# A change to a kernel

A Trainium2 kernel in raw Bass. Each change is traced through the code before it is run; then its result is given, and at the end why.

## The inputs

From the reference program:

~~~python
D_MODEL = 1024
BATCH = 1
SEQ = 1024
DEPTH = 1
GRID_W = 64
CTX_LEN = 256
N_MOD = 6
EPS = 1e-6
RW_HEAD_DIM = 64
RW_HEADS = (D_MODEL // 2) // RW_HEAD_DIM
RW_WIDTH = RW_HEADS * RW_HEAD_DIM
RW_DECAY_LORA = 64
RW_AAA_LORA = 64
RW_GATE_LORA = 128
RW_GN_EPS = 1e-5 * RW_HEAD_DIM
CONV_K = 3
HG_KEY_DIM = 64
HG_VAL_DIM = 64
HG_HEADS = (D_MODEL // 2) // HG_VAL_DIM
HG_KWIDTH = HG_HEADS * HG_KEY_DIM
HG_VWIDTH = HG_HEADS * HG_VAL_DIM
HG_CHUNK = 32
D_MIX = RW_WIDTH + HG_VWIDTH
IN_SPLITS = (RW_WIDTH, RW_WIDTH, RW_WIDTH, 2 * RW_DECAY_LORA, 2 * RW_AAA_LORA, RW_GATE_LORA,
             HG_KWIDTH, HG_KWIDTH, HG_KWIDTH, HG_VWIDTH, HG_VWIDTH)
P_IN = sum(IN_SPLITS)
N_EXPERTS = 64
N_GROUPS = 8
TOPK_GROUPS = 4
TOP_K = 8
D_EXPERT = D_MODEL // 4
D_SHARED = D_MODEL // 4
ROUTE_SCALE = 2.5
MOE_BLOCK = 256
CONV_WIDTH = 4
MIX_WIDTH = 2 * D_MODEL
ATT_HEAD_DIM = 64
ATT_WIDTH = MIX_WIDTH // 4
ATT_HEADS = ATT_WIDTH // ATT_HEAD_DIM
Q_BLOCK = 128
SSD_HEAD_DIM = 64
def setup_inputs(seed=0):
    out = dict(first_inputs(seed))
    for name, value in second_inputs(seed + 1).items():
        if name != "x":
            out[name + "_2"] = value
    return out
def setup_inputs(seed=0):
    import zlib
    import numpy as np
    out = dict(_drawn_inputs(seed))
    spreads = {}
    factors = {'rw_lnx_g': 2.978,
     'rw_lnx_b': 5.606,
     'hg_norm_g': 2.914,
     'q_norm_g_2': 8.0,
     'k_norm_g_2': 8.0,
     'ssd_conv_b_2': 3.518,
     'lru_b_a_2': 63.082,
     'lru_b_x_2': 29.348}
    for name, (base, spread) in spreads.items():
        noise = np.random.default_rng([zlib.crc32(name.encode()), seed]).standard_normal(out[name].shape)
        drawn = base * np.exp(spread * noise) if base else spread * noise
        out[name] = jnp.asarray(drawn.astype(out[name].dtype))
    for name, factor in factors.items():
        out[name] = (out[name] * factor).astype(out[name].dtype)
    return out
~~~

## The kernel

This version passes the check below. Parts that the changes do not touch are left out, as marked.

~~~python
from contextlib import ExitStack
import concourse.bass as bass
from concourse import mybir
import numpy as np
F32 = mybir.dt.float32
F32R = mybir.dt.float32r
I32 = mybir.dt.int32
U32 = mybir.dt.uint32
ALU = mybir.AluOpType
ACT = mybir.ActivationFunctionType
AX = mybir.AxisListType
P = 128
BANK = 512
D = 1024
KD = D // P
SEQ = 1024
# ... lines 17 to 20 left out
HEAD = 64
# ... lines 22 to 28 left out
HG_CHUNK = 32
HG_CHUNKS = TOK // HG_CHUNK
TILES = TOK // P
LAT_TILES = SEQ // P
# ... lines 33 to 39 left out
N_EXPERTS = 64
N_GROUPS = 8
TOPK_GROUPS = 4
TOP_K = 8
# ... lines 44 to 46 left out
SSD_WIDTH = SSD_HEADS * HEAD
# ... lines 48 to 62 left out
def steps(eng, n, unroll, body):
    if n >= 2 * unroll:
# ... lines 65 to 67 left out
        done = n // unroll * unroll
    else:
        done = 0
    for s in range(done, n):
        body(s, s % unroll, s // unroll)
class Stage:
    def __init__(self, nc, name):
        self.nc, self.name, self.ctx, self.sems = nc, name, ExitStack(), []
    def __enter__(self):
        self.ctx.__enter__()
        self.ctx.enter_context(self.nc.allow_non_contiguous_dma(reason="columns of small parameters"))
# ... lines 79 to 81 left out
    def sb(self, name, shape, dt=F32):
        return self.ctx.enter_context(self.nc.sbuf_tensor(f"{self.name}_{name}", shape, dt))
    def psum(self, name, shape):
        return self.ctx.enter_context(self.nc.psum_tensor(f"{self.name}_{name}", shape, F32))
    def sem(self, name):
        self.sems.append(self.ctx.enter_context(self.nc.semaphore(f"{self.name}_{name}")))
# ... lines 88 to 97 left out
def build_constants(nc, ctx):
    def sb(name, shape):
        return ctx.enter_context(nc.sbuf_tensor(name, shape, F32))
# ... lines 101 to 103 left out
        "eye": sb("eye", [P, HEAD]),
        "rw_mask": sb("rw_mask", [P, 8, 4, HEAD]),
# ... lines 106 to 109 left out
    with Stage(nc, "consts") as st:
        block = st.block()
        @block.gpsimd
        def _(pool):
# ... lines 114 to 130 left out
            for half in range(2):
                rows = slice(half * HEAD, (half + 1) * HEAD)
# ... lines 133 to 137 left out
            for d in range(2):
# ... lines 139 to 141 left out
                for half in range(2):
                    rows = slice(half * HEAD, (half + 1) * HEAD)
# ... lines 144 to 205 left out
def norm_columns(nc, consts, name, sources, params, dst, keep=None, tiles=None):
    with Stage(nc, name) as st:
# ... lines 208 to 221 left out
        def each(eng, body):
            done = 0
# ... lines 224 to 303 left out
        waits = full + (1 if rest else 0)
# ... lines 305 to 373 left out
def rwkv_prepare(nc, consts, proj, par, rw):
    with Stage(nc, "rwprep") as st:
# ... lines 376 to 395 left out
        gate = st.sb("gate", [P, SEQ])
# ... lines 397 to 460 left out
        def _(pe):
            pe.wait_ge(sig_gd, 1)
            def body(i, u, r):
# ... lines 464 to 470 left out
                for d in range(2):
                    rows = slice(d * HEAD, (d + 1) * HEAD)
# ... lines 473 to 622 left out
def last_of(ap, n):
    return ap.rearrange("p (h o) -> p h o", o=1).broadcast_to([ap.shape[0], ap.shape[1], n])
class Counts:
    def __init__(self, units, steps_of):
        self.at = {}
# ... lines 628 to 630 left out
    def wait(self, eng, sem, n, name):
        if n >= 0:
            eng.wait_ge(sem, self.at[n, name])
def rwkv_mix(nc, consts, rw, par, mix):
    PAIRS = TILES // 2
    UNITS = 2 * PAIRS
# ... lines 637 to 642 stand in the diff
        src = each("src", [P, 2, 5, 2, 2 * P])
        tot = each("tot", [P, 2, 8])
        az = each("az", [P, 8, P])
        bT, kT, vT = each("bT", [P, 4, P]), each("kT", [P, 4, P]), each("vT", [P, 4, P])
        at, cb, bkT, ck = (each(n, [P, 8, HEAD]) for n in ("at", "cb", "bkT", "ck"))
        T, TT, W = (each(n, [P, 8, HEAD]) for n in ("T", "TT", "W"))
        X = each("X", [P, 3, 8, HEAD])
# ... lines 650 to 663 left out
        products, by_vector, by_scalar, by_pool = ([st.sem(f"{n}{u}") for u in range(2)]
                                                   for n in ("products", "by_vector", "by_scalar", "by_pool"))
        LOADS = 10 + 2
        def latent(n):
            return n % PAIRS > 0
        def last(n):
            return n % PAIRS == PAIRS - 1
# ... lines 671 to 688 stand in the diff
        def dve_steps(n):
            out = ["tb", "at", "cb", "bk", "ck"]
            for l in range(1, LEVELS + 1):
                out += [f"w{l}", f"tt{l}"]
            out += ["wup", "m", "n", "c0"] + (["q"] if latent(n) else []) + ["c1", "c2"]
# ... lines 694 to 700 stand in the diff
            return out + (["y"] if second(n) else []) + (["gate"] if last(n) else [])
        PE, DV, AC, PO = (Counts(UNITS, f) for f in (pe_steps, dve_steps, act_steps, pool_steps))
        order = [(n, p) for n in range(UNITS) for p in slots(n)]
# ... lines 704 to 712 left out
        def first_tile(n, d):
            j = n % PAIRS
            return 2 * j if d == 0 else (TILES - 2 * j if j else 0)
# ... lines 716 to 726 stand in the diff
            sp.dma_start(lnx[:, 0, :], column(par["lnx_g"])).then_inc(once, 16)
            sp.dma_start(lnx[:, 1, :], column(par["lnx_b"])).then_inc(once, 16)
            for n in range(UNITS):
                z = n % 2
                for u in range(2):
                    PE.wait(sp, products[u], n - 2, "prodk")
                    DV.wait(sp, by_vector[u], n - 2, "c2" if last(n - 2) else "c3")
                    rows = slice(group(n, u) * P, (group(n, u) + 1) * P)
                    for d in range(2):
                        tk = slice(first_tile(n, d) * P, first_tile(n, d) * P + 2 * P)
                        for j, name in enumerate(("a", "r", "b", "k")):
                            sp.dma_start(src[u][:, z, j, d, :], rw[name][d, rows, tk]).then_inc(loaded[u][z], 16)
                        sp.dma_start(src[u][:, z, 4, d, :], rw["v"][rows, tk]).then_inc(loaded[u][z], 16)
                        ch = slice(first_tile(n, d) * 2, first_tile(n, d) * 2 + 4)
                        sp.dma_start(tot[u][:, z, 4 * d:4 * d + 4], rw["tot"][d, rows, ch]).then_inc(loaded[u][z], 16)
                    if n % PAIRS == 2:
                        if n > PAIRS:
                            sp.wait_ge(stored[u], 16)
                        for j, name in enumerate(("bonus", "gate")):
                            sp.dma_start(bg[u][:, j, :], rw[name][rows, :]).then_inc(bg_loaded[u], 16)
                if n == PAIRS + 1 or n == UNITS - 1:
                    g = 0 if n == PAIRS + 1 else 1
                    for u in range(2):
                        PO.wait(sp, by_pool[u], (g + 1) * PAIRS - 1, "gate")
                        r = slice((2 * u + g) * P, (2 * u + g + 1) * P)
                        sp.dma_start(mix[r, :], res[u][:, :]).then_inc(stored[u], 16)
            for u in range(2):
# ... lines 754 to 764 stand in the diff
                            to = (k % per_bank) * n_col
                            op = nc.tensor.matmul(b[half(c), bank + k // per_bank, to:to + n_col], lhs[half(c), k, :],
                                                  rhs[half(c), k, :], start=True, stop=True)
                    return op
                if p == "turn":
                    pe.wait_ge(loaded[u][z], (n // 2 + 1) * (16 * LOADS))
                    for j, name in ((0, "ta"), (2, "tb"), (3, "tk"), (4, "tv")):
                        if j == 0:
                            DV.wait(pe, by_vector[u], n - 1, "norm" if last(n - 1) else "y" if latent(n - 1) else "c3")
                            if last(n - 1):
                                AC.wait(pe, by_scalar[u], n - 1, "back")
                        bank = (0, 0, 1, 2, 3)[j]
# ... lines 777 to 780 left out
                elif p in ("prodb", "prodk"):
                    j, bank = (2, 0) if p == "prodb" else (3, 2)
                    if p == "prodb":
                        AC.wait(pe, by_scalar[u], n, "ta")
                        DV.wait(pe, by_vector[u], n, "tb")
                    else:
                        AC.wait(pe, by_scalar[u], n, "tv")
                    for e in range(4):
                        for c in range(2):
                            tk = slice((e % 2) * P + c * HEAD, (e % 2) * P + (c + 1) * HEAD)
                            for h in range(2):
                                op = nc.tensor.matmul(b[half(c), bank + h, e * P:(e + 1) * P], x[half(h), j, e // 2, tk],
                                                      x[half(h), 0:2, e // 2, tk], start=True, stop=True)
                    op.then_inc(products[u], 1)
# ... lines 795 to 827 stand in the diff
                    diag(1, TT[u], az[u], P, 4).then_inc(products[u], 1)
                elif p == "mn":
# ... lines 830 to 841 stand in the diff
                            op = nc.tensor.matmul(to, kT[u][half(c), e, half(h)], vT[u][half(c), e, half(h)],
# ... lines 843 to 860 stand in the diff
                    op.then_inc(products[u], 1)
                elif p[0] == "c":
                    s = int(p[1])
                    DV.wait(pe, by_vector[u], n, f"c{s - 1}" if s else "n")
                    for d in range(2):
                        t, c = chunk_of(s, d)
                        for h in range(2):
                            op = nc.tensor.matmul(b[half(h), 1, (2 * s + d) * HEAD:(2 * s + d + 1) * HEAD],
                                                  m[u][half(h), c, 2 * d + t, :], S[u][half(h), z, s, d, :], start=True, stop=True)
                    op.then_inc(products[u], 1)
                elif p == "inter":
                    DV.wait(pe, by_vector[u], n, "c2")
                    AC.wait(pe, by_scalar[u], n, "y")
# ... lines 874 to 880 left out
                    op.then_inc(products[u], 1)
                elif p == "back":
                    DV.wait(pe, by_vector[u], n, "norm")
                    for t in range(LAT_TILES):
                        op = nc.tensor.transpose(b[:, t // 4, (t % 4) * P:(t % 4 + 1) * P], yacc[u][:, t, :], consts["ident"][:, :])
                    op.then_inc(products[u], 1)
            interleaved(body)
        @block.scalar
        def _(act):
            act.wait_ge(once, 32)
            def body(n, p, u, b):
                def to(out, in_, name):
# ... lines 893 to 905 stand in the diff
                    PE.wait(act, products[u], n, p)
                    nc.scalar.copy(yi[u][:].rearrange("p h e t -> p (h e t)"), b[:, 0, :]).then_inc(by_scalar[u], 1)
                elif p == "square":
                    DV.wait(act, by_vector[u], n, "mean")
                    PO.wait(act, by_pool[u], n - PAIRS, "gate")
                    if n > PAIRS:
                        act.wait_ge(stored[u], 16)
                    nc.scalar.activation(res[u][:, :], yacc[u][:].rearrange("p t k -> p (t k)"), ACT.Square)\
                        .then_inc(by_scalar[u], 1)
                elif p == "root":
                    DV.wait(act, by_vector[u], n, "var")
                    nc.scalar.activation(stat[u][:, 2, :], stat[u][:, 1, :], ACT.Sqrt).then_inc(by_scalar[u], 1)
                elif p == "back":
                    PE.wait(act, products[u], n, "back")
# ... lines 920 to 923 left out
                    op.then_inc(by_scalar[u], 1)
            interleaved(body)
        @block.vector
        def _(dve):
            def body(n, p, u, b):
                z = n % 2
# ... lines 930 to 938 stand in the diff
                        PE.wait(dve, products[u], n - 2, "inter")
                        nc.vector.memset(S[u][:, z, 0], 0.0)
                    PE.wait(dve, products[u], n, "tb")
                    nc.vector.tensor_copy(bT[u][:].rearrange("t e k -> t (e k)"), b[:, 1, :]).then_inc(by_vector[u], 1)
                elif p == "prodb":
                    masked(at, 0, 0, MASK_AFTER, "prodb", "at")
                    masked(cb, 0, 1, MASK_FROM, "prodb", "cb")
                elif p == "prodk":
                    masked(bkT, 2, 0, MASK_AFTER, "prodk", "bk")
# ... lines 948 to 958 stand in the diff
                elif p == "mn":
                    PE.wait(dve, products[u], n, p)
                    nc.vector.tensor_tensor(
                        m[u][:], b[:, 1:3, 0:4 * HEAD].rearrange("p c (e t) -> p c e t", e=4),
                        eye8.rearrange("p (c e) t -> p c e t", c=2), ALU.add).then_inc(by_vector[u], 1)
                    nc.vector.tensor_tensor(
                        nn[u][:], b[:, 1:3, 4 * HEAD:].rearrange("p c (e t) -> p c e t", e=4),
                        tot[u][:, z].rearrange("p (e c o) -> p c e o", e=4, o=1).broadcast_to([P, 2, 4, HEAD]),
                        ALU.mult).then_inc(by_vector[u], 1)
                elif p == "query":
                    PE.wait(dve, products[u], n, p)
                    nc.vector.tensor_tensor(
                        q[u][:], x[:, 1].rearrange("p d (t c k) -> p c (d t) k", t=2, c=2),
                        b[:, 2:4, 0:4 * HEAD].rearrange("p c (e t) -> p c e t", e=4), ALU.add).then_inc(by_vector[u], 1)
# ... lines 973 to 1002 left out
                elif p == "var":
                    AC.wait(dve, by_scalar[u], n, "square")
                    nc.vector.tensor_reduce(stat[u][:, 1, :], res[u][:, :].rearrange("p (t v) -> p t v", v=HEAD), AX.X, ALU.add)
                    dve.drain()
                    nc.vector.tensor_scalar(stat[u][:, 1, :], stat[u][:, 1, :], 1.0 / HEAD, RW_GN_EPS, ALU.mult, ALU.add)\
                        .then_inc(by_vector[u], 1)
                elif p == "norm":
                    AC.wait(dve, by_scalar[u], n, "root")
                    nc.vector.reciprocal(stat[u][:, 3, :], stat[u][:, 2, :])
                    dve.drain()
                    nc.vector.tensor_tensor(heads(yacc[u][:]), heads(yacc[u][:]), last_of(stat[u][:, 3, :], HEAD), ALU.mult)\
                        .then_inc(by_vector[u], 1)
            interleaved(body)
        @block.gpsimd
        def _(pool):
# ... lines 1018 to 1028 stand in the diff
                        level(X[u][:, l % 3], l).then_inc(by_pool[u], 1)
                elif p in ("w1", "w2"):
                    l = int(p[1]) + 3
                    PE.wait(pool, products[u], n, p)
                    level(X[u][:, l % 3], l).then_inc(by_pool[u], 1)
                elif p == "intra" and second(n):
                    AC.wait(pool, by_scalar[u], n, "y")
                    DV.wait(pool, by_vector[u], n - 1, "y")
# ... lines 1037 to 1166 left out
def hgrn_scan(nc, consts, proj, hg):
    NC = P // HG_CHUNK
    with Stage(nc, "hgscan") as st:
        def pair(name, shape):
# ... lines 1171 to 1201 left out
        def _(sp):
            def body(n, r, d, t, out, nxt):
                tk = bass.ds(t * P, P)
# ... lines 1205 to 1215 left out
        def _(pe):
# ... lines 1217 to 1228 left out
            def body(n, r, d, t, out, nxt):
                pe.wait_ge(copied, n + 1)
                pe.wait_ge(o_used, n + 2)
                for c in range(NC):
                    w = quarter(d, c)
                    rows = slice(w * HG_CHUNK, (w + 1) * HG_CHUNK)
# ... lines 1235 to 1284 left out
        def _(dve):
# ... lines 1286 to 1296 left out
            def body(n, r, d, t, out, nxt):
# ... lines 1298 to 1311 left out
                if out:
                    for c in range(NC):
                        w = quarter(d, c)
                        rows = slice(w * HG_CHUNK, (w + 1) * HG_CHUNK)
# ... lines 1316 to 1400 left out
def linear_tokens(nc, name, act, w, resid, out, gain=None):
    K = w.shape[0]
    KT = K // P
    with Stage(nc, name) as st:
# ... lines 1405 to 1415 left out
        products, used = st.sem("products"), st.sem("used")
# ... lines 1417 to 1472 left out
def route(nc, h2, router_w, router_b, gates, chosen):
    GE = N_EXPERTS // N_GROUPS
    with Stage(nc, "route") as st:
# ... lines 1476 to 1485 left out
        once, products, scored, used = st.sem("once"), st.sem("products"), st.sem("scored"), st.sem("used")
# ... lines 1487 to 1556 left out
def shared_expert(nc, consts, h2, acc, wg, wu, wdn, gates, chosen, tb, table):
    MT = D_EXPERT // P
    NE = N_EXPERTS
    T8 = LAT_TILES
    OWN = (SUBS + P - 1) // P
    LANE_BITS, BLOCK_BITS, GROUP_BITS = (n.bit_length() - 1 for n in (LANES, P, PER_BLOCK))
    with Stage(nc, "shared") as st:
# ... lines 1564 to 1567 left out
        before = st.sb("before", [P, P])
# ... lines 1569 to 1577 left out
        slot = st.sb("slot", [P, 3, T8, TOP_K])
        slot_i = st.sb("slot_i", [P, 2, T8, TOP_K], I32)
        to = st.sb("to", [P, T8 * TOP_K], U32)
        rows = st.sb("rows", [P, T8, TOP_K, 4])
# ... lines 1582 to 1584 left out
        loaded, gu_ready, sg_ready, hid_ready, y_ready, y_used = (
            st.sem(n) for n in ("loaded", "gu_ready", "sg_ready", "hid_ready", "y_ready", "y_used"))
        iotas, below_made, counted, own_made, turned, empty_sent, rows_made, rows_sent, fetched = (
            st.sem(n) for n in ("iotas", "below_made", "counted", "own_made", "turned", "empty_sent", "rows_made", "rows_sent",
                                "fetched"))
        sent = tb["sent"]
        st.sems.append(sent)
        block = st.block()
        PARTS = MT * (SEQ // BANK)
        DOWN = LAT_TILES * (D // BANK)
        @block.sync
        def _(sp):
            for j, src in enumerate((wg, wu)):
# ... lines 1598 to 1601 left out
            sp.wait_ge(rows_sent, 1)
            sp.dma_start(tb["slots"][:, 0:BLOCKS, :], table.rearrange("(p j) c -> p j c", p=P)).then_inc(fetched, 16)
            sp.wait_ge(fetched, 16)
        @block.gpsimd
        def _(pool):
            nc.gpsimd.iota(tok[:, :], [[P, T8]], base=0, channel_multiplier=1, allow_small_or_imprecise_dtypes=True)
# ... lines 1608 to 1610 left out
            nc.gpsimd.iota(empty[:, :, 1], [[0, BLOCKS]], base=SEQ * TOP_K, channel_multiplier=1,
                           allow_small_or_imprecise_dtypes=True).then_inc(iotas, 1)
            pool.wait_ge(empty_sent, 16)
            pool.wait_ge(rows_made, 1)
# ... lines 1615 to 1620 stand in the diff
            pool.sem_inc(rows_sent, 1)
        @block.tensor
        def _(pe):
            pe.wait_ge(below_made, 1)
            nc.tensor.matmul(pd[:, 0, :], consts["ones"][:, :], below[:, 0:T8, :].rearrange("p t e -> p (t e)"),
                             start=True, stop=False)
            nc.tensor.matmul(pd[:, 0, :], before[:, :], chosen[:].rearrange("p t e -> p (t e)"), start=False, stop=True)
            nc.tensor.matmul(pd[:, 1, 0:NE], consts["ones"][:, :], below[:, T8, :], start=True, stop=True)\
# ... lines 1629 to 1708 left out
            nc.vector.tensor_copy(tb["done"][0:1, :], cnt_i[0:1, 1, :])
# ... lines 1710 to 1746 left out
def routed_experts(nc, consts, yn, scale, bias, tb, routed, results):
    NB = BLOCKS
    MT = D_EXPERT // P
    WS = 4
    BS = 4
# ... lines 1752 to 1758 stand in the diff
        xT = st.sb("xT", [P, 2, KD, P])
        sg = st.sb("sg", [P, D_EXPERT])
        hid = st.sb("hid", [P, D_EXPERT])
# ... lines 1762 to 1766 left out
        p_y = st.psum("p_y", [P, 2, BANK])
        loaded = [st.sem(f"loaded{w}") for w in range(WS)]
        gathered = [st.sem(f"gathered{u}") for u in range(2)]
        scattered = [st.sem(f"scattered{u}") for u in range(2)]
        idx_made, x_turned, xT_made, gu_ready, sg_made, hid_made, h_turned, hT_made, y_ready, y_made = (
            st.sem(n) for n in ("idx_made", "x_turned", "xT_made", "gu_ready", "sg_made", "hid_made", "h_turned", "hT_made",
# ... lines 1773 to 1783 left out
        def uses(r, b):
            return r * (BS // 2) + (b // 2 + 1)
# ... lines 1786 to 1803 left out
        def _(pool):
            def gather(j, b, r):
                pool.wait_ge(idx_made, j + 1)
                if not isinstance(j, int) or j >= 2:
                    pool.wait_ge(x_turned, j - 1)
                pool.sem_inc(gather_turn, 1)
                nc.gpsimd.indirect_dma_start(xg[:, b % 2, :], None, yn, bass.IndirectOffsetOnAxis(ap=idx[b][:, :], axis=0))\
                    .then_inc(gathered[b % 2], 16)
            def scatter(j, b, r):
                pool.wait_ge(y_made, j + 1)
                if not isinstance(j, int) or j >= 1:
                    pool.wait_ge(scattered[(b - 1) % 2], 16 * uses(r + (b - 1) // BS, (b - 1) % BS))
                pool.sem_inc(scatter_turn, 1)
                nc.gpsimd.indirect_dma_start(results, bass.IndirectOffsetOnAxis(ap=yidx[b % 2][:, :], axis=0),
                                             y[:, b % 2, :], None).then_inc(scattered[b % 2], 16)
# ... lines 1819 to 1827 stand in the diff
                pool.wait_ge(scattered[u], 16 * (NB // 2))
                pool.wait_ge(gathered[u], 16 * (NB // 2 + 2 - u))
        @block.tensor
        def _(pe):
            def turn(j, b, r):
                pe.wait_ge(gathered[b % 2], 16 * uses(r, b))
                if not isinstance(j, int) or j >= 1:
# ... lines 1835 to 1875 left out
        def _(act):
# ... lines 1877 to 1883 left out
            def body(j, b, r):
                columns(j + 1, b + 1)
                act.wait_ge(gu_ready, j + 1)
                if not isinstance(j, int) or j >= 1:
                    act.wait_ge(hid_made, j)
                nc.scalar.activation(sg[:, :], p_gu[:, 0:D_EXPERT], ACT.Silu).then_inc(sg_made, 1)
                act.wait_ge(h_turned, j + 1)
                nc.scalar.copy(hT[:].rearrange("p m t -> p (m t)"), p_h[:, 0:MT * P]).then_inc(hT_made, 1)
            turns(act, body)
# ... lines 1893 to 1918 stand in the diff
    with Stage(nc, "sum") as st:
        part = st.sb("part", [P, 2, TOP_K, D])
# ... lines 1921 to 1923 left out
        HALF = TOP_K // 2
        @block.sync
        def _(sp):
            for t in range(LAT_TILES):
                if t >= 2:
                    sp.wait_ge(summed, t - 1)
                sp.dma_start(part[:, t % 2], results[0:TOP_K * SEQ, :].rearrange("(r t) d -> t r d", r=TOP_K)
# ... lines 1931 to 1996 left out
def modulated_norm(nc, consts, name, sources, norm_g, mods, shift_at, dst, keep=None, tiles=None):
# ... lines 1998 to 2015 left out
def first_block(nc, consts, i, s):
# ... lines 2017 to 2019 left out
    with nc.sbuf_tensor("hT", [P, KD, TOK], F32) as hT:
# ... lines 2021 to 2033 left out
def moe_block(nc, consts, i, s):
    mods, x1 = s["mods"], s["x1"]
    with ExitStack() as ctx:
        def sb(name, shape, dt=F32):
            return ctx.enter_context(nc.sbuf_tensor("moe_" + name, shape, dt))
        acc = sb("acc", [P, LAT_TILES, D])
        scale, bias = sb("scale", [P, 2, KD]), sb("bias", [P, 2, KD])
        tb = {"slots": sb("slots", [P, BLOCKS + 4, 4]), "owner": sb("owner", [1, SUBS], I32),
              "done": sb("done", [1, N_EXPERTS], I32), "sent": ctx.enter_context(nc.semaphore("rows_sent"))}
        with nc.sbuf_tensor("h2", [P, KD, SEQ], F32) as h2, \
                nc.sbuf_tensor("gates", [P, LAT_TILES, N_EXPERTS], F32) as gates, \
                nc.sbuf_tensor("chosen", [P, LAT_TILES, N_EXPERTS], F32) as chosen:
            modulated_norm(nc, consts, "norm2", [(x1, 0, 0)], i["norm2_g"][0], mods, 3 * D, h2, s["yn"], (scale, bias))
            route(nc, h2, i["router_w"][0], i["router_b"][0], gates, chosen)
            shared_expert(nc, consts, h2, acc, i["sh_w_gate"][0], i["sh_w_up"][0], i["sh_w_down"][0], gates, chosen, tb,
                          s["table"])
        routed_experts(nc, consts, s["yn"], scale, bias, tb,
# ... lines 2051 to 2168 left out
def attention(nc, consts, proj, at, out):
    KA = HEAD + 2
    NT = LAT_TILES
    with Stage(nc, "attn") as st:
# ... lines 2173 to 2178 left out
        after = st.sb("after", [P, P])
# ... lines 2180 to 2257 left out
        def _(dve):
# ... lines 2259 to 2263 left out
            def top(h, u, t):
                dve.wait_ge(logits, h * NT + (t + 1))
                diag = ps[:, t % 2, t * P:(t + 1) * P]
# ... lines 2267 to 2408 left out
def ssd_scan(nc, consts, proj, par, sd, mix):
    XT, G, HG = SSD_WIDTH // P, SSD_GROUPS, SSD_HEADS // SSD_GROUPS
    with Stage(nc, "ssd") as st:
# ... lines 2412 to 2425 left out
        L = st.sb("L", [P, SSD_HEADS, P])
        s = st.sb("s", [P, SSD_WIDTH])
        y = st.sb("y", [P, SSD_WIDTH])
        t1 = st.sb("t1", [P, SSD_WIDTH])
# ... lines 2430 to 2449 left out
        def _(sp):
            sp.dma_start(dskip[:, :], par["d"].rearrange("(o e) -> o e", o=1).broadcast_to([P, SSD_HEADS])).then_inc(once, 16)
            sp.dma_start(ng[:, :], column(par["norm_g"])).then_inc(once, 16)
            def body(i, u, r):
                tk = bass.ds(i * P, P)
# ... lines 2455 to 2551 left out
        def _(pool):
            def body(i, u, r):
                pool.wait_ge(L_made, i + 1)
                pool.wait_ge(cb_made, i + 1)
                for g in range(G):
                    part = L[:, g * HG:(g + 1) * HG, :]
# ... lines 2558 to 2611 left out
def rglru(nc, proj, par, mix):
    with Stage(nc, "lru") as st:
# ... lines 2614 to 2627 left out
        once, loaded, conv_made, lam_abs, gates_ready, i_made, th_made, root_made, z_made, sent, used = (
# ... lines 2629 to 2721 left out
def second_block(nc, consts, i, s, out):
    h, proj, mix = s["h"], s["proj2"], s["mix2"]
    with nc.sbuf_tensor("uT", [P, KD, SEQ], F32) as uT:
# ... lines 2725 to 2742 left out
        return nc.dram_tensor(name, shape, F32, kind="Internal").ap()
# ... lines 2744 to 2761 left out
        consts = build_constants(nc, ctx)
# ... lines 2763 to 2770 left out
_OUTS = [((1, SEQ, D), "float32")]
def kernel(**inputs):
# ... lines 2773 to 2782 left out
    shape, dtype = _OUTS[0]
# ... lines 2784 to 2787 left out
~~~

## The check

Each version is built for the chip and then run in the instruction-level simulator with its race detector on. The run must end, and the outputs must be finite and agree with the reference within bounds. A version can fail by a data race, a semaphore race, a deadlock, NaN or inf, wrong values, a read of memory that it has not written, or a refusal by the build. The simulator fills memory that was never written with NaN and refuses most reads of bytes that still belong to an earlier tile.

## Change 1, to the kernel above

~~~diff
--- before.py
+++ after.py
@@ -637,6 +637,7 @@
     MASK_AFTER, MASK_FROM, MASK_LEVEL = 0, 1, 2
     LEVELS = 5
     OFFSET = 11
+    SWAPPED = [(2, 3), (1, 3), (2, 3), (1, 3), (2, 3), ()]
     with Stage(nc, "rwmix") as st:
         def each(name, shape):
             return [st.sb(f"{name}{u}", shape) for u in range(2)]
@@ -671,18 +672,18 @@
         def second(n):
             return n % PAIRS > PAIRS // 2
         def slots(n):
-            out = ["turn", "prodb", "prodk", "t0"]
+            out = ["turn", "prodb", "prodk", "t0", "zed"]
             for l in range(1, LEVELS + 1):
-                out += [f"w{l}", f"t{l}"] + (["zed"] if l == 1 else [])
+                out += [f"w{l}", f"t{l}"]
             out += ["wup", "mn"] + (["intra"] if latent(n) else []) + ["c0"] + (["query"] if latent(n) else []) + ["c1", "c2"]
             out += ["c3"] if not last(n) else []
             out += ["inter"] if latent(n) else []
             out += ["mean", "square", "var", "root", "norm", "back", "gate"] if last(n) else []
             return out
         def pe_steps(n):
-            out = ["ta", "tb", "tk", "tv", "prodb", "prodk", "t0"]
+            out = ["ta", "tb", "tk", "tv", "prodb", "prodk", "t0", "zed"]
             for l in range(1, LEVELS + 1):
-                out += [f"w{l}"] + ([f"t{l}"] if l < LEVELS else []) + [f"tt{l}"] + (["zed"] if l == 1 else [])
+                out += [f"w{l}"] + ([f"t{l}"] if l < LEVELS else []) + [f"tt{l}"]
             out += ["wup", "mn"] + (["intra"] if latent(n) else []) + ["c0"] + (["query"] if latent(n) else []) + ["c1", "c2"]
             out += ["c3"] if not last(n) else []
             return out + (["inter"] if latent(n) else []) + (["back"] if last(n) else [])
@@ -694,7 +695,7 @@
             out += ["c3"] if not last(n) else []
             return out + (["y"] if latent(n) else []) + (["mean", "var", "norm"] if last(n) else [])
         def act_steps(n):
-            out = ["ta", "tk", "tv", "t0", "t1", "zed"] + [f"t{l}" for l in range(2, LEVELS)]
+            out = ["ta", "tk", "tv", "t0", "zed"] + [f"t{l}" for l in range(1, LEVELS)]
             return out + ["wup"] + (["y"] if latent(n) else []) + (["square", "root", "back"] if last(n) else [])
         def pool_steps(n):
             out = ["tt"] + [f"x{l}" for l in range(1, LEVELS + 1)]
@@ -716,11 +717,24 @@
         def chunk_of(step, d):
             return (step // 2, step % 2) if d == 0 else (1 - step // 2, 1 - step % 2)
         def combos(ap):
-            return ap.rearrange("p (h e) t -> p h e t", h=2)
-        def mask(k):
-            return consts["rw_mask"][:, k].rearrange("p (o e) t -> p o e t", o=1).broadcast_to([P, 2, 4, HEAD])
-        def quads(ap):
-            return ap.rearrange("p (h e t) -> p h e t", h=2, e=4)
+            return ap.rearrange("p (e h) t -> p e h t", h=2)
+        def mask(k, rows=slice(0, P), es=slice(0, 4)):
+            v = consts["rw_mask"][rows, k, es].rearrange("p e (o t) -> p e o t", o=1)
+            return v.broadcast_to([v.shape[0], v.shape[1], 2, HEAD])
+        def half(c):
+            return slice(c * HEAD, (c + 1) * HEAD)
+        def crosses(l):
+            return tuple(sorted(set(SWAPPED[l - 1]) ^ set(SWAPPED[l])))
+        def by_bank(across):
+            return list(zip([e for e in range(4) if e not in across], across))
+        def part(es):
+            step = es[1] - es[0]
+            return slice(es[0], es[1] + 1, step)
+        def pair_of_banks(b, bank):
+            return b[:, bank:bank + 2, 0:4 * HEAD].rearrange("p f (i t) -> p f i t", i=2)
+        def sides(tile, across):
+            pattern = {(2, 3): "p (f i x) -> p f i x", (1, 3): "p (i f x) -> p f i x"}[across]
+            return tile[:].rearrange("p k t -> p (k t)").rearrange(pattern, i=2, f=2)
         eye8 = over(consts["eye"][:, :], 8)
         @block.sync
         def _(sp):
@@ -754,11 +768,20 @@
                 sp.wait_ge(stored[u], 32)
         @block.tensor
         def _(pe):
-            def half(c):
-                return slice(c * HEAD, (c + 1) * HEAD)
             def body(n, p, u, b):
                 z = n % 2
                 x = src[u][:, z]
+                def crossed(bank, lhs, rhs, at_other, across):
+                    for i, pair in enumerate(by_bank(across)):
+                        for h in range(2):
+                            for f, e in enumerate(pair):
+                                for c in range(2):
+                                    at = 1 - c if e in at_other else c
+                                    k, to = 2 * e + h, (2 * i + h) * HEAD
+                                    op = nc.tensor.matmul(b[half(1 - at if f else at), bank + f, to:to + HEAD],
+                                                          lhs[half(at), k, :], rhs[half(at), k, :] if rhs is not None else
+                                                          consts["eye"][half(at), :], start=True, stop=True)
+                    return op
                 def diag(bank, lhs, rhs, n_col=HEAD, per_bank=8):
                     for k in range(8):
                         for c in range(2):
@@ -795,33 +818,28 @@
                 elif p == "t0":
                     PO.wait(pe, by_pool[u], n, "tt")
                     DV.wait(pe, by_vector[u], n, "cb")
+                    crossed(0, TT[u], None, SWAPPED[0], SWAPPED[0]).then_inc(products[u], 1)
+                elif p == "zed":
+                    DV.wait(pe, by_vector[u], n, "ck")
                     for k in range(8):
+                        h, e = k % 2, k // 2
                         for c in range(2):
-                            op = nc.tensor.matmul(b[half(c), 0, k * HEAD:(k + 1) * HEAD], TT[u][half(c), k, :],
-                                                  consts["eye"][half(c), :], start=True, stop=True)
-                    op.then_inc(products[u], 1)
-                elif p == "zed":
-                    DV.wait(pe, by_vector[u], n, "bk")
-                    AC.wait(pe, by_scalar[u], n, "t0")
-                    for k in range(8):
-                        h, e = k // 4, k % 4
-                        for c in range(2):
-                            op = nc.tensor.matmul(b[half(c), 0, k * HEAD:(k + 1) * HEAD], bkT[u][half(c), k, :],
+                            op = nc.tensor.matmul(b[half(c), 2, k * HEAD:(k + 1) * HEAD], bkT[u][half(c), k, :],
                                                   vT[u][half(c), e, half(h)], start=True, stop=True)
                     op.then_inc(products[u], 1)
                 elif p[0] == "w" and p != "wup":
                     l = int(p[1])
                     PO.wait(pe, by_pool[u], n, f"x{l}")
                     AC.wait(pe, by_scalar[u], n, f"t{l - 1}")
-                    if l == 1:
-                        DV.wait(pe, by_vector[u], n, "ck")
-                    diag(1, X[u][:, l % 3], T[u]).then_inc(products[u], 1)
+                    crossed(0, X[u][:, l % 3], T[u], (), SWAPPED[l - 1]).then_inc(products[u], 1)
                 elif p[0] == "t":
                     l = int(p[1])
                     DV.wait(pe, by_vector[u], n, f"w{l}")
                     if l < LEVELS:
-                        diag(2, TT[u], W[u]).then_inc(products[u], 1)
-                    diag(3, W[u], TT[u]).then_inc(products[u], 1)
+                        crossed(0, TT[u], W[u], SWAPPED[l - 1], SWAPPED[l - 1]).then_inc(products[u], 1)
+                    if l == 1:
+                        AC.wait(pe, by_scalar[u], n, "zed")
+                    crossed(2, W[u], TT[u], SWAPPED[l - 1], crosses(l)).then_inc(products[u], 1)
                 elif p == "wup":
                     DV.wait(pe, by_vector[u], n, f"tt{LEVELS}")
                     AC.wait(pe, by_scalar[u], n, f"t{LEVELS - 1}")
@@ -830,12 +848,12 @@
                     DV.wait(pe, by_vector[u], n, "wup")
                     AC.wait(pe, by_scalar[u], n, "wup")
                     for k in range(8):
-                        h, e = k // 4, k % 4
+                        h, e = k % 2, k // 2
                         for c in range(2):
                             nc.tensor.matmul(b[half(h), 1 + c, e * HEAD:(e + 1) * HEAD], wu[u][half(c), k, 0:HEAD],
                                              bT[u][half(c), e, half(h)], start=True, stop=True)
                     for k in range(8):
-                        h, e = k // 4, k % 4
+                        h, e = k % 2, k // 2
                         for c in range(2):
                             to = b[half(h), 1 + c, (4 + e) * HEAD:(5 + e) * HEAD]
                             nc.tensor.matmul(to, bT[u][half(c), e, half(h)], wu[u][half(c), k, HEAD:P], start=True, stop=False)
@@ -843,18 +861,17 @@
                                                   start=False, stop=True)
                     op.then_inc(products[u], 1)
                 elif p == "intra":
-                    AC.wait(pe, by_scalar[u], n, "zed")
                     for k in range(8):
-                        h, e = k // 4, k % 4
+                        h, e = k % 2, k // 2
                         for c in range(2):
-                            to = b[half(c), 0, k * HEAD:(k + 1) * HEAD]
+                            to = b[half(c), 0, (4 * h + e) * HEAD:(4 * h + e + 1) * HEAD]
                             nc.tensor.matmul(to, cb[u][half(c), k, :], wu[u][half(c), k, HEAD:P], start=True, stop=False)
                             op = nc.tensor.matmul(to, ck[u][half(c), k, :], vT[u][half(c), e, half(h)], start=False, stop=True)
                     op.then_inc(products[u], 1)
                 elif p == "query":
                     DV.wait(pe, by_vector[u], n, "n")
                     for k in range(8):
-                        h, e = k // 4, k % 4
+                        h, e = k % 2, k // 2
                         for c in range(2):
                             op = nc.tensor.matmul(b[half(h), 2 + c, e * HEAD:(e + 1) * HEAD], wu[u][half(c), k, 0:HEAD],
                                                   cb[u][half(c), k, :], start=True, stop=True)
@@ -893,13 +910,14 @@
                     PE.wait(act, products[u], n, name)
                     nc.scalar.copy(out, in_).then_inc(by_scalar[u], 1)
                 if p == "turn":
-                    to(combos(az[u][:, :, 0:HEAD]), b[:, 0, :].rearrange("t (e h k) -> t h e k", e=4, h=2), "ta")
+                    to(az[u][:, :, 0:HEAD], b[:, 0, :].rearrange("t (k i) -> t k i", k=8), "ta")
                     to(kT[u][:].rearrange("t e k -> t (e k)"), b[:, 2, :], "tk")
                     to(vT[u][:].rearrange("t e k -> t (e k)"), b[:, 3, :], "tv")
                 elif p in ("t0", "t1", "t2", "t3", "t4"):
-                    to(T[u][:].rearrange("p k t -> p (k t)"), b[:, 0 if p == "t0" else 2, :], p)
+                    l = max(int(p[1]), 1)
+                    to(sides(T[u], SWAPPED[l - 1]), pair_of_banks(b, 0), p)
                 elif p == "zed":
-                    to(az[u][:, :, HEAD:P], b[:, 0, :].rearrange("p (k t) -> p k t", k=8), p)
+                    to(az[u][:, :, HEAD:P], b[:, 2, :].rearrange("p (k t) -> p k t", k=8), p)
                 elif p == "wup":
                     to(wu[u][:, 0:4, :].rearrange("p k t -> p (k t)"), b[:, 1, :], p)
                 elif p == "intra":
@@ -930,9 +948,9 @@
                 x = src[u][:, z]
                 def heads(ap):
                     return ap.rearrange("p t (h v) -> p (t h) v", h=2)
-                def masked(out, bank, part, k, step, name):
+                def masked(out, bank, side, k, step, name):
                     PE.wait(dve, products[u], n, step)
-                    v = b[:, bank:bank + 2, :].rearrange("p h (e j t) -> p h e j t", e=4, j=2)[:, :, :, part, :]
+                    v = b[:, bank:bank + 2, :].rearrange("p h (e j t) -> p e h j t", e=4, j=2)[:, :, :, side, :]
                     nc.vector.tensor_tensor(combos(out[u][:]), v, mask(k), ALU.mult).then_inc(by_vector[u], 1)
                 if p == "turn":
                     if n % PAIRS == 0:
@@ -948,11 +966,19 @@
                     masked(ck, 2, 1, MASK_FROM, "prodk", "ck")
                 elif p[0] == "w" and p != "wup":
                     PE.wait(dve, products[u], n, p)
-                    nc.vector.tensor_tensor(W[u][:], b[:, 1, :].rearrange("p (k t) -> p k t", k=8), eye8, ALU.add)\
+                    nc.vector.tensor_tensor(sides(W[u], SWAPPED[int(p[1]) - 1]), pair_of_banks(b, 0),
+                                            eye8, ALU.add)\
                         .then_inc(by_vector[u], 1)
                 elif p[0] == "t" and p != "t0":
                     PE.wait(dve, products[u], n, "t" + p)
-                    nc.vector.tensor_copy(TT[u][:].rearrange("p k t -> p (k t)"), b[:, 3, :]).then_inc(by_vector[u], 1)
+                    across = crosses(int(p[1]))
+                    if across == (1, 2):
+                        for f, es in enumerate(zip(*by_bank(across))):
+                            op = nc.vector.tensor_copy(TT[u][:].rearrange("p k t -> p (k t)").rearrange("p (e x) -> p e x", e=4)[:, part(es)],
+                                                       b[:, 2 + f, 0:4 * HEAD].rearrange("p (i t) -> p i t", i=2))
+                        op.then_inc(by_vector[u], 1)
+                    else:
+                        nc.vector.tensor_copy(sides(TT[u], across), pair_of_banks(b, 2)).then_inc(by_vector[u], 1)
                 elif p == "wup":
                     PE.wait(dve, products[u], n, p)
                     nc.vector.tensor_copy(wu[u][:, 4:8, :].rearrange("p k t -> p (k t)"), b[:, 2, :]).then_inc(by_vector[u], 1)
@@ -1018,11 +1044,17 @@
             def body(n, p, u, b):
                 def level(out, l):
                     return nc.gpsimd.tensor_tensor(combos(out), combos(at[u][:]), mask(MASK_LEVEL + l), ALU.mult)
+                def first_level(to, at_rows, es):
+                    pool.drain()
+                    nc.gpsimd.tensor_tensor(combos(TT[u][:])[to, es], combos(at[u][:])[at_rows, es],
+                                            mask(MASK_LEVEL, at_rows, es), ALU.mult)
                 if p == "prodb":
                     DV.wait(pool, by_vector[u], n, "at")
                     DV.wait(pool, by_vector[u], n - 1, f"tt{LEVELS}")
                     PE.wait(pool, products[u], n - 1, "wup")
-                    level(TT[u][:], 0)
+                    first_level(slice(0, P), slice(0, P), slice(0, 2))
+                    for c in range(2):
+                        first_level(half(1 - c), half(c), slice(2, 4))
                     pool.drain()
                     nc.gpsimd.tensor_tensor(TT[u][:], TT[u][:], eye8, ALU.add).then_inc(by_pool[u], 1)
                     for l in range(1, 4):
@@ -1615,6 +1647,8 @@
             for t in range(T8):
                 for r in range(TOP_K):
                     n = t * TOP_K + r
+                    if n >= 4:
+                        pool.wait_ge(sent, 16 * (n - 3))
                     nc.gpsimd.indirect_dma_start(table, bass.IndirectOffsetOnAxis(ap=to[:, n:n + 1], axis=0),
                                                  rows[:, t, r, :], None).then_inc(sent, 16)
             pool.wait_ge(sent, 16 * T8 * TOP_K)
@@ -1752,7 +1786,7 @@
     with Stage(nc, "routed") as st:
         wgu = st.sb("wgu", [P, WS, KD, 2, D_EXPERT])
         wd = st.sb("wd", [P, WS, MT, D])
-        rows = st.sb("rows", [P, BS, 4])
+        gate = st.sb("gate", [P, 2])
         idx = [st.sb(f"idx{b}", [P, 1], U32) for b in range(BS)]
         yidx = [st.sb(f"yidx{u}", [P, 1], U32) for u in range(2)]
         xg = st.sb("xg", [P, 2, D])
@@ -1819,9 +1853,9 @@
             for b in range(3):
                 gather(b, b, 0)
             def body(j, b, r):
+                gather(j + 3, (b + 3) % BS, r + (b + 3) // BS)
                 if not isinstance(j, int) or j >= 1:
                     scatter(j - 1, (b - 1) % BS, r + (b - 1) // BS)
-                gather(j + 3, (b + 3) % BS, r + (b + 3) // BS)
             turns(pool, body)
             scatter(NB - 1, BS - 1, NB // BS - 1)
             for u in range(2):
@@ -1893,26 +1927,27 @@
         @block.vector
         def _(dve):
             def indices(j, b):
-                nc.vector.tensor_copy(rows[:, b, :], tb["slots"][:, bass.ds(j, 1), :].rearrange("p o c -> p (o c)"))
-                dve.drain()
-                nc.vector.tensor_copy(idx[b][:, :], rows[:, b, 0:1]).then_inc(idx_made, 1)
+                nc.vector.tensor_copy(idx[b][:, :], tb["slots"][:, bass.ds(j, 1), 0]).then_inc(idx_made, 1)
             def result(j, b, r):
                 if not isinstance(j, int) or j >= 2:
                     dve.wait_ge(scattered[b % 2], 16 * (uses(r, b) - 1))
-                nc.vector.tensor_copy(yidx[b % 2][:, :], rows[:, b, 1:2])
+                nc.vector.tensor_copy(yidx[b % 2][:, :], tb["slots"][:, bass.ds(j, 1), 1])
+                nc.vector.tensor_copy(gate[:, b % 2:b % 2 + 1], tb["slots"][:, bass.ds(j, 1), 2])
+                dve.drain()
                 dve.wait_ge(y_ready, j + 2)
-                nc.vector.tensor_scalar(y[:, b % 2, :], p_y[:].rearrange("p h n -> p (h n)"), rows[:, b, 2:3], None,
+                nc.vector.tensor_scalar(y[:, b % 2, :], p_y[:].rearrange("p h n -> p (h n)"), gate[:, b % 2:b % 2 + 1], None,
                                         ALU.mult).then_inc(y_made, 1)
                 dve.drain()
             for j in range(3):
                 indices(j, j)
             def body(j, b, r):
+                if not isinstance(j, int) or j >= 1:
+                    dve.wait_ge(gathered[(b - 1) % 2], 16 * uses(r + (b - 1) // BS, (b - 1) % BS))
+                indices(j + 3, (b + 3) % BS)
                 dve.wait_ge(sg_made, j + 1)
                 nc.vector.tensor_tensor(hid[:, :], sg[:, :], p_gu[:, D_EXPERT:2 * D_EXPERT], ALU.mult).then_inc(hid_made, 1)
                 if not isinstance(j, int) or j >= 1:
                     result(j - 1, (b - 1) % BS, r + (b - 1) // BS)
-                    dve.wait_ge(gathered[(b - 1) % 2], 16 * uses(r + (b - 1) // BS, (b - 1) % BS))
-                indices(j + 3, (b + 3) % BS)
             turns(dve, body)
             result(NB - 1, BS - 1, NB // BS - 1)
 def gather_results(nc, acc, results):
~~~

### Trace

1. Hunks in order.
- `SWAPPED` is added.
- `slots`, `pe_steps` and `act_steps` move "zed" to follow "t0".
- `combos` and `mask` go from k = 4h+e to k = 2e+h. Helpers `half`, `crosses`, `by_bank`, `part`, `pair_of_banks` and `sides` are added.
- PE: `crossed` serves t0/w/t/tt on bank pairs 0-1 and 2-3. "zed" moves from bank 0 to bank 2. mn/intra/query are re-indexed, and intra loses its "zed" wait.
- ACT and DVE copies follow. Pool's first level is written in three pieces.
- Table scatter: `pool.wait_ge(sent, 16 * (n - 3))`.
- Routed: `rows` becomes `gate` [P,2], gather is issued before scatter, and `indices` moves to the head of the DVE body.

2. Step lists. PE issues …, t0, zed, w1, t1, tt1. ACT does t0, zed, t1. DVE's list is unchanged. Each slot's code follows its list, so `Counts` agree. Every new wait points at an earlier slot or an earlier engine step of the same slot, so no cycle arises.

3. Banks 0-1. t0 writes both after `DV.wait(... "cb")`, the last reader of prodb. w1 rewrites them after AC "t0". t1 waits for DV "w1", and w2 waits for AC "t1". After w5, intra writes bank 0. Does its lost "zed" wait matter? Bank 0 was last read by DVE's w5, which precedes tt5, and wup waited for tt5 and AC "t4". Bank 0 is free.

4. Banks 2-3. zed waits for "ck", the later reader of prodk. tt1 waits for AC "zed" under `if l == 1`. tt2 comes after DV "w2", which follows tt1 in DVE's list. wup uses banks 1-2 after tt5. az's upper half is written after PE "zed" of unit n, later than wup of n-1 on PE, whose matmuls complete in order.

5. Row tiles. The Trainium skill's PSUM page says two TensorE writes from different row tiles of one tiling mode into one bank and quadrant collide when nothing orders them. `half(1 - at if f else at)` sends row half 0 to output half 0 in the first bank and to half 1 in the second. Within the `crossed` calls each bank × half thus receives one row half only; zed, intra and wup pair `half(c)` with `half(c)`, and wup's waits for tt5 and AC "t4" stand between it and the crossed writes to bank 1.

6. Swap bookkeeping. Initially TT of e = 2,3 sits in the other half: `first_level(half(1 - c), half(c), slice(2, 4))`. t0 has at_other (2,3) and across (2,3), so T returns to its natural place. w1 takes X and T in place and flips e = 2,3, so W sits where TT does. t1 reads both there and flips back. tt1 flips crosses(1) = (1,2), leaving swapped (1,3) = SWAPPED[1]. Levels 2 to 4 also cross (1,2), and level 5 crosses (2,3) to reach (). wup therefore sees natural TT.

7. Column placement. For (2,3) the pairs are (0,2),(1,3), so e = 2f+i, which is `(f i x)`. For (1,3) they are (0,1),(2,3), so e = 2i+f, which is `(i f x)`. For (1,2) they are (0,1),(3,2): bank 2 holds e = 0,3 and `part((0,3))` is slice(0,4,3); bank 3 holds 1,2 and the slice is (1,3,1). All match.

8. Re-indexing. `masked` yields p e h t, matching `combos`. az from `(k i)`, zed, wup, mn and query all use k = 2e+h. intra writes column 4h+e, preserving yi's old order.

9. Operand shapes. W's add takes out and in0 as [128,2,2,128] and `eye8` as [128,8,64]. Element order and totals (512) agree, so values are right. Whether the builder demands equal shapes is not printed, and the Trainium skill does not say; some build risk stays open. Pool's 64-row pieces move data between partition halves: both inputs start at the same row, a drain stands before each piece and before the eye add, and only the eye add increments.

10. Routed order. gather(j+3) needs idx_made j+4, now made at the head of DVE body j after gather j-1 has landed, so idx[(j+3)%4] is free. It also needs x_turned j+2, so turn j+1 has read xg's slot. Could delaying scatter(j-1) lock? result(j+1), in body j+2, is its first DVE consumer. DVE body j-1 needs only scatter j-4. The printed lines show no cycle. PE's body is left out.

11. `gate`. Both [P,1] copies precede `dve.drain()`, and the tensor_scalar reads the column afterwards. yidx follows the wait for scatter j-2. Slots are fetched in the shared stage. At most one gather per `gathered` semaphore is outstanding: gather j+1 needs turn j-1, which waited for gather j-1.

12. Table scatters. For n = 0..3 four indirect DMAs are issued, each `.then_inc(sent, 16)`, with nothing between them. At n = 4 the pool waits for sent ≥ 16 with DMAs 0 to 3 all outstanding. Which increment meets it? The intended one is DMA 0, but DMA 1, 2 or 3, or a mixture of their per-engine +1 writes, can reach 16 first. At n = 30 the wait is for 432 = 16·27 with 30 issued: only 27 completions' worth are demanded, from any of them. At n = 63 it is for 960 of 1008 issued. Only the final wait for 16·64 = 1024 names every DMA.

13. Does a queue order close this? The DMA page of the Trainium skill says DMAs through the same engine are not ordered in completion, and that two in flight on one semaphore let an intermediate wait pass by the other's increments; it asks for one semaphore per in-flight slot. Nothing after the intermediate wait reads scattered data, so values survive, but the wait itself is ambiguous, which is the semaphore race that the check names. By contrast `gathered` and `scattered` are split by parity and kept to one outstanding each. Before the change `sent` had only its full-total wait here.

14. Weighing. The rwkv rewrite closes in banks, halves and columns. The routed reorder shows no fault. The `eye8` shape is a lesser build risk. The wait on `sent` at n = 4 is ambiguous on every schedule, because four unordered increments can satisfy it. The forecast is a semaphore race, unless the detector treats this queue's completions as ordered.

Verdict before the run: it fails with a semaphore race (chance of passing: 35 in 100).

### Result

The version failed with a semaphore race.

~~~text
SemaphoreRace: Pool (I-16337) waits for semaphore $219 rows_sent >= 16, which can be met by Pool (I-16325) (incremented it to 16) and also by Pool (I-16334) (incremented it to 64): on hardware the wait may pass after either.
~~~

## Trying a fix

Step 12 found it: I-16337 is the wait for `sent` >= 16 at n = 4, and I-16325 and I-16334 match scatters 0 and 3, whose increments total 16 and 64. A repair must demand every increment issued so far, still leaving at most four scatters outstanding.

~~~diff
--- before.py
+++ after.py
@@ -1648,6 +1648,6 @@
                 for r in range(TOP_K):
                     n = t * TOP_K + r
-                    if n >= 4:
-                        pool.wait_ge(sent, 16 * (n - 3))
+                    if n > 0 and n % 4 == 0:
+                        pool.wait_ge(sent, 16 * n)
                     nc.gpsimd.indirect_dma_start(table, bass.IndirectOffsetOnAxis(ap=to[:, n:n + 1], axis=0),
                                                  rows[:, t, r, :], None).then_inc(sent, 16)
~~~

At n = 4 the wait asks for 64, the whole of four issued scatters, and at n = 60 for 960 of 60. Every later increment is issued behind the wait, so no other set can meet it. The final 1024 stays the full total. No semaphore is added, and the bound of four holds. The remaining risk is a hidden fault in the reordered routed stage, whose printed waits recount cleanly. Chance of passing: 84 in 100.

The patched version passed the check.

The pass confirms that a wait for everything issued so far is unambiguous on one semaphore. The patch cures the race but adds more order than needed: before every fourth scatter after the first group it drains all of them, where one semaphore per slot would need only scatter n - 4 done, so the sliding overlap is given up. The try's statement that a repair must demand every increment issued so far holds only while all the scatters share one semaphore. The reordered routed stage passed with it and was not tested alone; the patched version was not run on a chip.

## Why change 1 failed

The check refuses a wait whose count can be met by different sets of unordered increments. The basis is the Trainium skill's DMA page: DMAs through one engine complete in no fixed order, so a partial total on a shared semaphore does not say which DMA has landed. A full total of what has been issued does say it, and increments ordered after the wait cannot meet it. Before the change the only wait printed for `sent` here was such a full total, behind all the scatters.

On a chip the values would stand: the intermediate waits only throttle, nothing printed reads the table between them, and the final wait for 1024 needs every increment. The version before had no such throttle, so a loose one is no worse. Not run on a chip.

The trace in hindsight. Step 12 decided it, with step 13 supplying the completion rule; both hold. Recounted: 16·27 = 432 with 30 issued, and 960 asked of 16·63 = 1008 issued. Step 13's one semaphore per in-flight slot is one cure; the patched version shows that a full total on one semaphore also serves.

Step 9's doubt about `eye8` shapes is settled: the failing version was built and ran, and the patched version keeps that add. The same pass clears, in the simulator, the bank, half and column work of steps 3 to 8 and the routed reorder of steps 10 and 11. Step 10 rested partly on PE's left-out body. No second fault was named.

To carry over. When a throttling wait is added to a run of DMAs that share one semaphore, count at each wait which increments may have arrived: if different sets of them can make up the value, the wait is ambiguous, even where a full-total wait at the end was sound. An increment that the wait does not count is safe if it is ordered after the wait, or after the increments that the wait counts.
